# A change to a kernel

A Trainium2 kernel in raw Bass. Each change is traced through the code before it is run; then its result is given, and at the end why.

## The inputs

From the reference program:

~~~python
D_MODEL = 1024
BATCH = 1
SEQ = 256
DEPTH = 2
GRID_W = 64
HEAD_DIM = 128
ATTN_WIDTH = D_MODEL
N_HEADS = ATTN_WIDTH // HEAD_DIM
N_KV_HEADS = 2
GROUP = N_HEADS // N_KV_HEADS
KV_WIDTH = N_KV_HEADS * HEAD_DIM
Q_BLOCK = 128
ROPE_THETA = 10000.0
ROPE_HALF = HEAD_DIM // 2
POOL_WINDOWS = (2, 4, 8, 16)
N_POOL_GROUPS = 4
POOL_WIDTH = D_MODEL // 2
POOL_GROUP_DIM = POOL_WIDTH // N_POOL_GROUPS
IN_COLS = ATTN_WIDTH + 2 * KV_WIDTH + POOL_WIDTH + 2 * D_MODEL
N_PEER_HEADS = 8
PEER_QUERY_DIM = 512
SUBKEY_DIM = PEER_QUERY_DIM // 2
N_KEYS = 128
N_EXPERTS = N_KEYS * N_KEYS
PEER_TOPK = 16
TOKEN_BLOCK = 128
N_ADA = 6
EPS = 1e-6
DEPTH_2 = 4
N_MIXERS = 3
HEAD_DIM_2 = 64
ROT_DIM = HEAD_DIM_2 // 4
ROPE_THETA_2 = 500000.0
NORM_EPS = 1e-6
D_FF = 4 * D_MODEL
DIFF_HEADS = D_MODEL // (2 * HEAD_DIM_2)
DIFF_QK_WIDTH = DIFF_HEADS * 2 * HEAD_DIM_2
DIFF_V_DIM = 2 * HEAD_DIM_2
DIFF_IN = 2 * DIFF_QK_WIDTH + DIFF_HEADS * DIFF_V_DIM
DENSE_Q_BLOCK = 128
MOBA_TOPK = 3
def setup_inputs(seed=0):
    out = dict(first_inputs(seed))
    for name, value in second_inputs(seed + 1).items():
        if name != "x":
            out[name + "_2"] = value
    return out
def setup_inputs(seed=0):
    import zlib
    import numpy as np
    out = dict(_drawn_inputs(seed))
    spreads = {}
    factors = {'q_norm_w': 8.0,
     'k_norm_w': 8.0,
     'pool_scale': 2.972,
     'mlp_norm_g_2': 3.204,
     'diff_lam_q2_2': 4.059,
     'diff_subln_g_2': 3.852,
     'swa_b_in_2': 25.668,
     'swa_sinks_2': 18.377,
     'final_norm_g_2': 7.86}
    for name, (base, spread) in spreads.items():
        noise = np.random.default_rng([zlib.crc32(name.encode()), seed]).standard_normal(out[name].shape)
        drawn = base * np.exp(spread * noise) if base else spread * noise
        out[name] = __import__('jax').numpy.asarray(drawn.astype(out[name].dtype))
    for name, factor in factors.items():
        out[name] = (out[name] * factor).astype(out[name].dtype)
    return out
~~~

## The kernel

This version passes the check below. Parts that the changes do not touch are left out, as marked.

~~~python
from contextlib import ExitStack
import concourse.bass as bass
import numpy as np
from concourse import mybir
F32 = mybir.dt.float32
F32R = mybir.dt.float32r
I32 = mybir.dt.int32
U32 = mybir.dt.uint32
ALU = mybir.AluOpType
ACT = mybir.ActivationFunctionType
AX = mybir.AxisListType.X
P = 128
D = 1024
S = 256
NT = S // P
KC = D // P
UC = 512
RING = 4
# ... lines 19 to 21 left out
EPS = 1e-6
# ... lines 23 to 27 left out
NKEY = 128
# ... lines 29 to 31 left out
NSET = 4
# ... lines 33 to 105 left out
DIFF = Mixer(16, 2, 128, 2048, 2, 1, 16, 0.125, "causal")
# ... lines 107 to 113 left out
    def __init__(self, ring=RING):
        self.ring = ring
        self.unit = 0
        self.lin = 0
        self.tr = 0
        self.norm = 0
        self.xn = 0
# ... lines 121 to 125 left out
        self.slot = [0] * ring
# ... lines 127 to 138 left out
SWA_HIGH_AT = {13: 0, 15: 1, 16: 2, 17: 3}
SPREAD_AT = {3: 1, 6: 2, 9: 3}
O_HIGH_AT = {5: 0, 7: 1, 9: 2, 12: 3}
# ... lines 142 to 146 left out
    at, n = {}, [0] * RING
    for u, slot in FIRST_UNITS + LATER_UNITS:
        n[slot] += 1
        at[u] = (slot, 16 * n[slot])
    return at
UNIT_AT = unit_table()
# ... lines 153 to 160 left out
def program(nc, T, out):
    with ExitStack() as ctx:
        def sb(name, shape, dt=F32):
            return ctx.enter_context(nc.sbuf_tensor(name, shape, dt))
        def sem(name):
            return ctx.enter_context(nc.semaphore(name))
# ... lines 167 to 171 left out
        ident = cst("ident")
        x = sb("x_res", [P, NT, D])
        xn = sb("xn", [P, NT, D])
        xT_at = nc.sbuf_base
        xT = sb("xT", [P, KC, S])
        tokb_at = nc.sbuf_base
        tokb = sb("tokb", [P, NT, D])
        proj_at = nc.sbuf_base
        proj = sb("proj", [P, NT, 4096])
        ring_at = nc.sbuf_base
        ring = sb("ring", [P, RING, KC, UC])
        vbuf_at = nc.sbuf_base
        vbuf = sb("vbuf", [P, GB, D])
        rowb = sb("rowb", [P, 2, D])
        prow = sb("prow", [P, P])
        pcol = sb("pcol", [P, P])
        modc = sb("modc", [P, 48])
        cact = sb("cact", [P, KC])
        aff = sb("aff", [P, 4, KC])
        wrow = sb("wrow", [P, 4, P])
        st = sb("st", [P, 64])
        sm = sb("sm", [P, 2, NT, S])
        pr = sb("pr", [P, 2, NT, S])
# ... lines 195 to 217 left out
        lin = ctx.enter_context(nc.psum_tensor("lin", [P, 4, 512], F32))
        psT = ctx.enter_context(nc.psum_tensor("psT", [P, 2, 512], F32))
        psS = ctx.enter_context(nc.psum_tensor("psS", [P, 2, 512], F32))
        ubuf = proj[:, :, :].rearrange("p t (b d) -> p (t b) d", d=D)
        poolw = vbuf[:, 0:4, :]
        qkT = vbuf[:, 4:8, :].rearrange("p b (h s) -> p (b h) s", s=S)
        mT = pT[:, :, :, :].rearrange("p a b s -> p (a b) s")
        mixT = xn[:, 0, :].rearrange("p (g s) -> p g s", s=S)
        pool_tmp = sm[:, :, :, :].rearrange("p a b s -> p a (b s)")
        qTx = sm[:, :, :, :].rearrange("p a b s -> p (a b) s")
        skT = pT[:, 0, :, :].rearrange("p a (b k) -> p (a b) k", k=NKEY)
        x_row = psT[:, :, :].rearrange("p b n -> p (b n)")
        topb = rope_t[:, :, :].rearrange("p a (b n) -> p a b n", b=2)
        skn = ring[:, 2, 0:2, :].rearrange("p j (q d) -> p j q d", q=2)
# ... lines 232 to 269 left out
        mix_at = [[proj[:, t, 0:4 * UC].rearrange("p (k n) -> p k n", n=UC) for t in range(2)],
                  [vbuf[:, 4 + 2 * t:6 + 2 * t, :].rearrange("p b (k n) -> p (b k) n", n=UC) for t in range(2)]]
        mix_sums = modc[:, 0:4 * NMIX]
        ada_acc = rope_t[:, :, :].rearrange("p (a b) n -> p a (b n)", a=2)
# ... lines 274 to 299 left out
        def part(p, which, kind, w):
# ... lines 301 to 308 left out
        mix_ld = [sem(f"next_mix_slot_loaded{i}") for i in range(2)]
        s_par = sem("params_loaded")
        s_poolw = sem("pool_weights_loaded")
        ld = [sem(f"ring_slot_loaded{i}") for i in range(RING)]
        x_ready = sem("x_ready")
        n_sq = sem("norm_squares")
        n_rec = sem("norm_reciprocal")
        n_rstd = sem("norm_rstd")
        xn_ready = sem("xn_ready")
        tr_done = sem("transposed")
        tr_used = sem("transposes_copied")
        lin_done = sem("linear_done")
        lin_used = sem("linear_copied")
# ... lines 322 to 324 left out
        s_ada = sem("ada_done")
        acc_ready = sem("ada_partial_sums_ready")
# ... lines 327 to 336 left out
        pv_done = sem("heads_done")
        pv_used = sem("heads_copied")
        pl_mm = sem("pool_matmuls")
# ... lines 340 to 345 stand in the diff
        q_done = sem("peer_query_done")
        q_used = sem("peer_query_copied")
        ps_done = sem("peer_scores_done")
        ps_used = sem("peer_scores_copied")
        idx_ready = sem("expert_indices_ready")
        u_ld = [sem(f"u_rows_landed{i}") for i in range(GB)]
        v_ld = [sem(f"v_set_landed{i}") for i in range(NSET)]
        u_free = sem("u_buffer_free")
        v_free = sem("v_set_free")
# ... lines 355 to 393 left out
        go = sem("layer_go")
        waits_met = sem("waits_met")
        cleared = [ld, sk_ld, mix_ld, [s_par, s_wide, s_poolw, x_ready, n_sq, n_rec, n_rstd,
# ... lines 397 to 403 stand in the diff
                   achain]]
        def wait_loop(eng, s, value, alone=False):
            eng.wait_ge(s, value)
            if alone and not isinstance(value, int):
                eng.sem_inc(waits_met, 1)
        def layer_end(eng, l):
            eng.sem_inc(arrive, 1)
# ... lines 411 to 413 left out
        def _(sp):
            def unit(u, src, *free):
# ... lines 416 to 420 left out
                sp.dma_start((raw_unit(slot) if u[0] == "in" or u in FIRST_ADA else ring[:, slot, :, :].rearrange("p k n -> p (k n)"))
                             .rearrange("p (k n) -> p k n", k=KC), src).then_inc(ld[slot], 16)
# ... lines 423 to 438 left out
            for l in range(DEPTH):
# ... lines 440 to 478 left out
                sp.dma_start(poolw, T["w_pool_o"][l].rearrange("(k p) n -> p k n", p=P)).then_inc(s_poolw, 16)
                unit(("w", 0), cols_of(T["w_out"][l], 0, UC), lin_done, 8)
                unit(("w", 1), cols_of(T["w_out"][l], UC, UC))
                def query_load(h, j, first):
                    if first:
                        sp.wait_ge(*summed(10 + j))
                    else:
                        wait_loop(sp, q_done, 2 * h - 2)
                    sp.dma_start(ring[:, j, :, :], cols_of(T["w_query"][l], h * UC, UC)
# ... lines 488 to 514 stand in the diff
                        keys_load(2 * hp + j, j, False)
                sp.wait_ge(v_free, NSET * 2 * PH)
                sp.dma_start(ring[:, 0, :, :], cols_of(T["w_in"][l + 1] if l + 1 < DEPTH else T["diff_w_in_2"][0], 0, UC)).then_inc(in0_ld, 16)
                if l + 1 == DEPTH:
# ... lines 519 to 524 left out
                sp.sem_inc(go, 1)
            C = Counts(RING2)
            C.slot[0] = -1
            for i, m in enumerate(MIXERS2):
# ... lines 529 to 559 left out
                with sp.Fori(0, 3) as r:
                    for k, src in enumerate((down[2 * r], up[2 * r + 2], down[2 * r + 1], up[2 * r + 3])):
                        wait_loop(sp, lo_ready, 16 * r + NPC * (u0 + k - RING2 + 1))
                        at = (u0 + k) % RING2
# ... lines 564 to 573 left out
        def _(pe):
            def tr_group(C, srcs):
                if C.tr >= 2:
                    pe.wait_ge(tr_used, C.tr - 1)
                for n, src in enumerate(srcs):
                    mm = pe.transpose(psT[:, C.tr % 2, n * P:(n + 1) * P], src, ident)
                mm.then_inc(tr_done, 1)
                C.tr += 1
            def tr_all(C, buf):
                for k in range(0, KC, 2):
                    tr_group(C, [buf[:, t, (k + b) * P:(k + b + 1) * P] for b in range(2) for t in range(NT)])
            def norm(C):
                C.norm += 1
                C.xn += 2
                pe.wait_ge(xn_ready, C.xn)
                tr_all(C, xn)
# ... lines 590 to 599 left out
            def linear_by_k(C, lhs, kc, rhs, at):
                pair = 2 * (C.lin % 2)
                if C.lin >= 2:
                    pe.wait_ge(lin_used, C.lin - 1)
                for k in range(kc):
                    at(k)
                    for t in range(NT):
                        mm = pe.matmul(lin[:, pair + t, :], lhs[:, k, t * P:(t + 1) * P], rhs[:, k, :],
                                       start=(k == 0), stop=(k == kc - 1))
                C.lin += 1
                mm.then_inc(lin_done, 1)
# ... lines 611 to 706 left out
            def mix_sum(n, first=False):
                q = n if first else SUM_AT["mix", n]
                acc = ada_acc[:, q % 2, :]
                pe.wait_ge(pre_acc if first else acc_ready, q + 1)
                done = pre_sum if first else s_ada
                for j in range(4):
                    mm = pe.matmul(psS[:, 0, 256 + 4 * n + j:256 + 4 * n + j + 1], acc[:, j * P:(j + 1) * P],
                                   cst("iota")[:, 1:2], start=True, stop=True, skip_group_check=True)
                mm.then_inc(done, 1)
            def ada_sum(n):
                q = SUM_AT["ada", n]
                pe.wait_ge(acc_ready, q + 1)
                acc = ada_acc[:, q % 2, :]
                row = {4: psS[:, 1, :], 5: psT[:, 1, :], 10: psS[:, 1, :], 11: psS[:, 1, :]}
                if n in row:
                    mm = pe.matmul(row[n], ones, acc, start=True, stop=True)
                else:
                    for j in range(4):
                        mm = pe.matmul(psS[:, 0, 4 * n + j:4 * n + j + 1], acc[:, j * P:(j + 1) * P], ones[:, 0:1],
                                       start=True, stop=True)
                mm.then_inc(s_ada, 1)
# ... lines 728 to 730 left out
            with pe.Fori(0, DEPTH) as l:
# ... lines 732 to 736 left out
                def sums_in(n):
                    def at(p):
                        if p == 2 and 1 <= n < 5:
                            ada_sum(3 + n)
                        if p == 3 and n == 7:
                            ada_sum(8)
# ... lines 743 to 769 left out
                pe.wait_ge(lin_used, C.lin)
# ... lines 771 to 774 left out
                def token_group(g):
                    tr_group(C, [tokb[:, t, (2 * g + b) * P:(2 * g + b + 1) * P] for b in range(2) for t in range(NT)])
# ... lines 777 to 779 left out
                def heads_at(k):
                    if k % 2 == 0:
                        pe.wait_ge(tr_used, tr0 + k // 2 + 1)
                    elif k < 4:
                        token_group(2 + k // 2)
# ... lines 785 to 824 stand in the diff
                        wait_loop(pe, ps_used, h)
                        wait_loop(pe, q_used, 2 * h)
                        wait_loop(pe, sk_used, h)
# ... lines 828 to 834 stand in the diff
                    b = (2, 3, 0, 1)[part]
                    if part == 0:
                        wait_loop(pe, sk_used, h + 1)
                    if part == 2:
                        wait_loop(pe, q_used, 2 * h + 1)
                    for k in range(KC):
                        mm = pe.matmul(psS[:, 1, (b % 2) * S:(b % 2 + 1) * S], ring[:, j, k, b * P:(b + 1) * P],
                                       xT[:, k, :], start=(k == 0), stop=(k == KC - 1))
                    if part % 2:
                        mm.then_inc(q_done, 1)
                def key_scores(h):
                    wait_loop(pe, q_used, 2 * h + 2)
                    for t in range(NT):
                        for q in range(2):
                            for c in range(2):
                                mm = pe.matmul(psS[:, 1, (2 * t + q) * NKEY:(2 * t + q + 1) * NKEY],
                                               qTx[:, 2 * q + c, t * P:(t + 1) * P], skT[:, 2 * q + c, :],
                                               start=(c == 0), stop=(c == 1))
                    mm.then_inc(ps_done, 1)
                def indices_by_pair(c, cb):
                    wait_loop(pe, ri_ready, c + 1)
                    if isinstance(c, int) and c == 1:
                        pe.wait_ge(it_used, 1)
                    pe.matmul(idx_at(cb), rep_i[:, cb % 2, :], cst("g16"), start=True, stop=True,
                              skip_group_check=True).then_inc(it_done, 1)
# ... lines 860 to 866 left out
                def expert_sum(h, j, t, ahead=True, asked=False, last=False):
# ... lines 868 to 870 left out
                    for s in range(NSET):
# ... lines 872 to 879 left out
                        if not last or t == 0:
                            mm.then_inc(v_free, 1)
                        elif s == NSET - 1:
                            mm.then_inc(last_sum, 1)
                        if asked and s < 2:
                            query_rows(h + 2, j, 2 * s)
# ... lines 886 to 903 stand in the diff
                indices_by_pair(1, 1)
                with pe.Fori(0, PH // 2 - 1) as hp:
                    for j in range(2):
                        weights_by_pair(2 * hp + j, j, 0)
                        query_keys(2 * hp + 2 + j, j)
# ... lines 909 to 919 left out
            pe.transpose(psT[:, 0, 0:80], rows2[0:80, :], ident[0:80, 0:80]).then_inc(p_tr, 1)
            pe.wait_ge(p_col, 1)
            def row_groups(C, first, used=None):
                if used is None:
                    pe.wait_ge(x_ready, 1)
# ... lines 925 to 935 left out
            def linear_piece(cols, p):
                pair = 2 * (C.lin % 2)
# ... lines 938 to 951 left out
            for i, m in enumerate(MIXERS2):
                if i == 0:
                    row_groups(C, 0)
                tr0, lin0 = C.tr - 2, C.lin
# ... lines 956 to 1075 left out
        def _(act):
            chain = [0]
            def link(ins):
                chain[0] += 1
                ins.then_inc(achain, 1)
                act.wait_ge(achain, chain[0])
# ... lines 1082 to 1099 left out
            def attention(C, m, beside=None):
                for i in range(m.nsub + 2):
# ... lines 1102 to 1111 left out
                    if i < m.nsub:
# ... lines 1113 to 1120 left out
                        for t in range(NT):
                            if m.join == 1:
                                to = pr[:, g % 2, t, 0:m.keys(t)]
                            else:
                                to = pair_exp(i, t)[:, 0:m.keys(t)]
                            low = (st[:, 12 + 2 * (g % 2) + t:13 + 2 * (g % 2) + t] if m is SWA else smax[:, g % 2, t:t + 1])
                            a = act.activation(to, sm[:, g % 2, t, 0:m.keys(t)], ACT.Exp, bias=low, scale=-1.0,
                                               accum_out=esum[:, i, t:t + 1])
# ... lines 1129 to 1138 left out
            with act.Fori(0, DEPTH) as l:
# ... lines 1140 to 1143 left out
                def first_high(n, p):
                    slot, landed = UNIT_AT["in", n] if n else (0, None)
# ... lines 1146 to 1158 left out
                for n in range(8):
# ... lines 1160 to 1165 left out
                    act.wait_ge(lin_done, C.lin + 1)
                    pair = 2 * (C.lin % 2)
                    a = act.activation(proj[:, :, n * UC:(n + 1) * UC], lin[:, pair:pair + 2, :],
                                       ACT.Copy if n < 4 else ACT.Sigmoid)
                    a.then_inc(lin_used, 1)
                    C.lin += 1
                    if n == 2:
                        act.wait_ge(lin_used, 3)
                        for t in range(NT):
                            for h in range(NQ1 + NKV1):
                                i = 10 * t + h
                                a = act.activation(square_scrap(i), proj[:, t, h * P:(h + 1) * P], ACT.Square,
                                                   accum_out=st[:, 24 + i:25 + i])
                        a.then_inc(hd_sq, 1)
                    if n == 4:
                        act.wait_ge(pl_mm, 1)
                        act.activation(mT.rearrange("p a s -> p (a s)"), x_row, ACT.Copy).then_inc(pl_cp, 1)
                    if n == 5:
                        act.wait_ge(pl_mm, 2)
                        act.wait_ge(p_col, 1)
                        for g in range(NPG):
                            a = act.activation(mixT[:, g, :], psT[:, g // 2, (g % 2) * S:(g % 2 + 1) * S], ACT.Copy, scale=pcol[:, 72 + g:73 + g])
# ... lines 1188 to 1196 stand in the diff
                    for half in range(2):
                        wait_loop(act, q_done, 2 * h + half + 1)
                        lo = 2 - 2 * half
                        act.activation(qTx[:, lo:lo + 2, :].rearrange("p a s -> p (a s)"), psS[:, 1, :], ACT.Copy).then_inc(q_used, 1)
                def token_rows(t):
                    act.activation(x_row, tokb[:, t, :], ACT.Copy).then_inc(xr_ready, 1)
                def gate_exp(h, j, t):
                    cb = NT * j + t
                    wait_loop(act, idx_ready, (h - j) * 2 + cb + 1)
                    act.activation(eg[:, cb, :], tops[:, cb, :], ACT.Exp, bias=nmx[:, cb, :],
                                   accum_out=ers[:, cb, 0:1]).then_inc(gate_ready, 1)
                def hidden_gelu(h, j, t):
# ... lines 1209 to 1217 stand in the diff
                    for j in range(2):
                        hidden_gelu(2 * hp + j, j, 0)
                        token_rows(1)
                        gate_exp(2 * hp + j, j, 1)
                        query_copies(2 * hp + 2 + j)
# ... lines 1223 to 1259 left out
            def high(kind="flat", w=D):
                q0 = NPC * C.unit
                slot, landed = C.next_slot()
                high_at(slot, landed, q0, kind, w, first=(q0 == 0))
            def high_with_xT(C, gains, kind="flat", w=D):
                q0 = NPC * C.unit
                slot, landed = C.next_slot()
# ... lines 1267 to 1364 left out
        def _(dve):
            chain = [0]
            def link(ins):
                chain[0] += 1
                ins.then_inc(dchain, 1)
                dve.wait_ge(dchain, chain[0])
# ... lines 1371 to 1398 left out
            def tr_copy(C, dst, scale=None, shift=None, bank=None):
                dve.wait_ge(tr_done, C.tr + 1)
                for b in range(2):
                    src = (psT[:, C.tr % 2, :] if bank is None else bank)[:, b * S:(b + 1) * S]
                    if scale is None:
                        ins = dve.tensor_copy(dst(b), src)
                    elif shift is None:
                        ins = dve.tensor_scalar(dst(b), src, scale(b), None, ALU.mult)
                    else:
                        ins = dve.tensor_scalar(dst(b), src, scale(b), shift(b), ALU.mult, ALU.add)
                ins.then_inc(tr_used, 1)
                C.tr += 1
            def tr_all(C, scale=None, shift=None):
                for k in range(0, KC, 2):
                    tr_copy(C, lambda b: xT[:, k + b, :],
                            None if scale is None else (lambda b: scale[:, k + b:k + b + 1]),
                            None if shift is None else (lambda b: shift[:, k + b:k + b + 1]))
            def residual_unit(C, gates, n):
                dve.wait_ge(lin_done, C.lin + 1)
                pair = 2 * (C.lin % 2)
                for t in range(NT):
                    xs = x[:, t, n * UC:(n + 1) * UC]
                    tmp = xn[:, t, n * UC:(n + 1) * UC]
                    link(dve.tensor_tensor(tmp, lin[:, pair + t, :], gates[:, n * UC:(n + 1) * UC], ALU.mult))
                    ins = dve.tensor_tensor(xs, xs, tmp, ALU.add)
                ins.then_inc(lin_used, 1)
                C.lin += 1
                if n == 1:
                    dve.wait_ge(lin_used, C.lin)
                    dve.sem_inc(x_ready, 1)
                    C.x += 1
# ... lines 1430 to 1554 left out
            def first_xT(C, g):
# ... lines 1556 to 1562 left out
                dve.wait_ge(tr_used, C.tr)
                dve.sem_inc(xf_ready, 1)
# ... lines 1565 to 1568 left out
            def partial_sums(acc, w, ready, half=None):
                if half != 1:
                    link(dve.tensor_scalar(acc, w[0], cact[:, 0:1], None, ALU.mult))
                for k in {None: range(1, KC), 0: range(1, KC // 2), 1: range(KC // 2, KC)}[half]:
                    ins = dve.scalar_tensor_tensor(out=acc, in0=w[k], scalar=cact[:, k:k + 1], in1=acc,
                                                   op0=ALU.mult, op1=ALU.add)
                    if k < KC - 1:
                        link(ins)
                    else:
                        ins.then_inc(ready, 1)
            def ada_unit(n, half=None):
                q = SUM_AT["ada", n]
                slot, landed = UNIT_AT["ada", n]
                src = raw_unit(slot).rearrange("p (k n) -> p k n", k=KC)
                if half != 1:
                    dve.wait_ge(ld[slot], landed)
# ... lines 1585 to 1595 stand in the diff
                    dve.wait_ge(s_ada, SUM_AT["ada", 9] + 1)
                sums = psS[:, 0, lo:lo + 16] if a else mix_sums[:, :]
                link(dve.tensor_tensor(modc[:, lo:lo + 16], sums, pcol[:, lo:lo + 16], ALU.add))
                link(dve.tensor_scalar(aff[:, a, :], modc[:, lo + 8:lo + 16], 1.0, None, ALU.add))
                link(dve.tensor_tensor(aff[:, a, :], aff[:, a, :], pcol[:, w:w + 8], ALU.mult))
            def gate_row(a, half, src):
                dve.wait_ge(s_ada, SUM_AT["ada", 6 * a + 4 + half] + 1)
# ... lines 1603 to 1615 left out
            dve.sem_inc(x_done, 2)
            with dve.Fori(0, DEPTH) as l:
# ... lines 1618 to 1687 left out
                dve.sem_inc(qk_ready, 1)
# ... lines 1689 to 1696 left out
                    gqa_columns(C, GQA, b)
                dve.wait_ge(lin_used, C.lin)
                attention(C, GQA)
                dve.wait_ge(pv_used, C.out)
# ... lines 1701 to 1738 stand in the diff
                def top16(src, work, n, v, iu):
                    link(dve.max(v[:, 0:8], src))
                    link(dve.max_index(iu[:, 0:8], v[:, 0:8], src))
                    link(dve.match_replace(work, v[:, 0:8], src, -3e38))
                    link(dve.max(v[:, 8:16], work))
                    link(dve.max_index(iu[:, 8:16], v[:, 8:16], work))
                def topk(h, j, t):
                    for part in range(4):
                        topk_part(h, j, t, part)
# ... lines 1748 to 1754 stand in the diff
                    if part < 2:
                        q = part
                        top16(topb[:, 2 * t + q, 0, :], topb[:, 2 * t + q, 1, :], NKEY, vals[:, q, :], idxu[:, q, :])
# ... lines 1758 to 1765 left out
                    if part == 2:
                        link(dve.tensor_copy(idxf[:, :, :], idxu[:, :, :]))
                        link(dve.tensor_tensor(m(0), down(vals[:, 0, :]), along(vals[:, 1, :]), ALU.add))
                        if not (isinstance(h, int) and h < 2):
                            wait_loop(dve, v_free, h * 8 + (4 * t - 8), alone=True)
# ... lines 1771 to 1784 left out
                    dve.sem_inc(idx_ready, 1)
# ... lines 1786 to 1789 left out
                                      ALU.mult).then_inc(ri_ready, 1)
                def along8(a):
                    return a.rearrange("p (a k) -> p a k", a=1).to_broadcast([P, 8, TOPK])
# ... lines 1793 to 1799 stand in the diff
                    c = (h - j) * 2 + cb
                    wait_loop(dve, xr_ready, c + 1)
                    for k in range(TOPK):
                        n = 16 * cb + k
                        wait_loop(dve, u_ld[n % GB], l * LANDED + (h - j) * 64 + 16 * (n // GB + 1))
# ... lines 1805 to 1810 stand in the diff
                    restart_chain()
                    link(dve.reciprocal(ers[:, cb, 1:2], ers[:, cb, 0:1]))
                    wait_loop(dve, gelu_ready, c + 1)
# ... lines 1814 to 1821 left out
                def stationaries(h, j, t):
                    cb = NT * j + t
                    c = (h - j) * 2 + cb
                    if not (isinstance(h, int) and h == 0):
                        wait_loop(dve, v_free, h * 8 + 4 * t)
                    wait_loop(dve, wt_done, c + 1)
                    grid = [P, 4, 4, 32]
                    dve.tensor_tensor(wst[:, cb % 2, :, :].rearrange("p (b s) n -> p b s n", b=4),
                                      cst("m32").rearrange("p (a s n) -> p a s n", a=1, s=4).to_broadcast(grid),
# ... lines 1831 to 1843 stand in the diff
                    stationaries(j, j, t)
                with dve.Fori(1, PH // 2 - 1) as hp:
                    for j in range(2):
                        for t in range(NT):
                            dots(2 * hp + j, j, t)
# ... lines 1849 to 2130 left out
~~~

## The check

Each version is built for the chip and then run in the instruction-level simulator with its race detector on. The run must end, and the outputs must be finite and agree with the reference within bounds. A version can fail by a data race, a semaphore race, a deadlock, NaN or inf, wrong values, a read of memory that it has not written, or a refusal by the build. The simulator fills memory that was never written with NaN and refuses most reads of bytes that still belong to an earlier tile. The race detector takes semaphore waits and drains, with what follows from them, as order. Queue order serves between TensorE's matmuls and transposes, except in the row-tile case below; on another engine it does not order a compute instruction's write after an earlier compute instruction's read, whatever the distance. It also counts as data races, when nothing orders them, two engines on one PSUM bank and 32-partition quadrant, reads included; two matmuls from different row tiles of one tiling mode into one bank and quadrant; and two Pool instructions in which different Q7 cores both read or both write the same 16 partitions, the cores being counted from each operand's start partition. A wait on an engine's compute instruction covers its earlier compute instructions. Most reads of SBUF or PSUM bytes last written under another tensor's name are refused, padding included.

## Change 1, to the kernel above

~~~diff
--- before.py
+++ after.py
@@ -340,6 +340,11 @@
         pl_cp = sem("pool_copied")
         tok_ready = sem("attention_rows_ready")
         merged_ready = sem("merged_ready")
+        x0_ready = sem("first_tile_x_ready")
+        rec0_ready = sem("first_tile_reciprocal")
+        rstd0_ready = sem("first_tile_rstd")
+        ps0_done = sem("first_tile_scores_done")
+        ps0_used = sem("first_tile_scores_copied")
         sk_ld = [sem(f"sub_keys_loaded{i}") for i in range(2)]
         sk_done = sem("sub_keys_transposed")
         sk_used = sem("sub_keys_copied")
@@ -397,7 +402,7 @@
                    xn_ready, tr_done, tr_used, lin_done, lin_used, p_tr, p_col, s_ada,
                    acc_ready, qk_ready, hn_sq, hn_rs, sc_done, sc_used, sm_max,
                    ex_done, pn_done, pt_copied, pt_done, pv_done, pv_used, pl_mm, pl_cp, tok_ready,
-                   merged_ready, sk_done, sk_used, q_done, q_used, ps_done, ps_used,
+                   merged_ready, x0_ready, rec0_ready, rstd0_ready, ps0_done, ps0_used, sk_done, sk_used, q_done, q_used, ps_done, ps_used,
                    idx_ready, u_free, v_free, h_ready, xr_ready, gate_ready, gelu_ready,
                    s_m8, ri_ready, it_done, it_used, rw_ready, wt_done, wst_ready,
                    rl_done, a_done, hi_ready, lo_ready, pc_used, xh_ready, xf_ready, xl_ready, lo3_ready, hd_sq, gate_read,
@@ -488,27 +493,26 @@
                                  if isinstance(h, int) else
                                  T["w_query"][l].rearrange("(k p) (h n) -> h p k n", p=P, n=UC)[h]).then_inc(ld[j], 16)
                 def keys_load(h, j, first):
-                    if first:
-                        sp.wait_ge(lin_done, 13)
-                    else:
+                    if not first:
                         wait_loop(sp, sk_done, h - 1)
-                    sp.dma_start(skn[:, j, :, :], T["sub_keys"][l].rearrange("h q n d -> h n q d")[h]).then_inc(sk_ld[j], 16)
+                    sp.dma_start((pr if first else skn)[:, j, :, :], T["sub_keys"][l].rearrange("h q n d -> h n q d")[h]).then_inc(sk_ld[j], 16)
                 def mix_load(n, *free):
                     sp.wait_ge(*free)
                     for t in range(2):
                         sp.dma_start(mix_at[n % 2][t], cols_of(T["ada_w"][1 - l], n * UC, UC)[:, 4 * t:4 * t + 4, :]).then_inc(mix_ld[n % 2], 16)
                 mix_load(0, pv_done, GQA.nout)
                 mix_load(1, pv_done, GQA.nout)
+                for j in range(2):
+                    keys_load(j, j, True)
                 mix_load(2, acc_ready, SUM_AT["mix", 0] + 1)
                 ada(10, lin_done, 9)
                 mix_load(3, acc_ready, SUM_AT["mix", 1] + 1)
                 ada(11, lin_done, 10)
                 for j in range(2):
                     query_load(j, j, True)
-                for j in range(2):
-                    keys_load(j, j, True)
                 sp.wait_ge(s_ada, len(SUMS))
                 sp.dma_start(m8[:, :], T["consts"][:, CRES:CW]).then_inc(s_m8, 16)
+                sp.wait_ge(lin_done, 18)
                 with sp.Fori(1, PH // 2) as hp:
                     for j in range(2):
                         query_load(2 * hp + j, j, False)
@@ -785,40 +789,78 @@
                 def first_mixes(k):
                     if k == 2:
                         mix_sum(0)
+                    if k == 4:
                         mix_sum(1)
-                def last_sums(k):
-                    if k == 2:
-                        ada_sum(11)
                 for n in range(2):
                     slot, landed = UNIT_AT["o", n]
                     pe.wait_ge(ld[slot], landed)
                     linear_by_k(C, xT, KC, ring[:, slot, :, :], heads_at if n == 0 else first_mixes)
-                tr1 = C.tr
-                def first_merged(k):
-                    if k == 0:
-                        mix_sum(2)
-                        ada_sum(10)
+                def half_linear(bank, t, lhs, kc, rhs, at=None):
+                    for k in range(kc):
+                        if at is not None:
+                            at(k)
+                        mm = pe.matmul(lin[:, bank, :], lhs[:, k, t * P:(t + 1) * P], rhs[:, k, :],
+                                       start=(k == 0), stop=(k == kc - 1))
+                    C.lin += 1
+                    mm.then_inc(lin_done, 1)
+                def row_group(bank, src):
+                    for n in range(4):
+                        mm = pe.transpose(bank[:, n * P:(n + 1) * P], src(n), ident)
+                    mm.then_inc(tr_done, 1)
+                    C.tr += 1
+                def merged_rows(t):
+                    for g in range(2):
+                        pe.wait_ge(merged_ready, 2 * t + g + 1)
+                        row_group(psT[:, g, :], lambda n: tokb[:, t, (4 * g + n) * P:(4 * g + n + 1) * P])
+                def normed_rows(t, bank):
+                    C.xn += 1
+                    pe.wait_ge(xn_ready, C.xn)
+                    for g in range(2):
+                        row_group(bank(g), lambda n: xn[:, 1 - t, (4 * g + n) * P:(4 * g + n + 1) * P])
+                def rows_back(t):
+                    for g in range(2):
+                        row_group(lin[:, g, :], lambda n: xT[:, 4 * g + n, t * P:(t + 1) * P])
+                def out_columns(u):
+                    slot, landed = UNIT_AT["w", u]
+                    pe.wait_ge(ld[slot], landed)
+                    return ring[:, slot, :, :]
+                def copied_from(tr):
+                    def at(k):
+                        if k % 4 == 0:
+                            pe.wait_ge(tr_used, tr + k // 4 + 1)
+                    return at
+                def second_gate(k):
                     if k == 2:
-                        pe.wait_ge(merged_ready, 1)
-                        token_group(0)
-                        token_group(1)
-                def rest_merged(k):
-                    if k % 2 == 0:
-                        pe.wait_ge(tr_used, tr1 + k // 2 + 1)
-                    elif k == 3:
-                        pe.wait_ge(merged_ready, 2)
-                        token_group(2)
-                        token_group(3)
+                        ada_sum(11)
+                def first_query(t):
+                    for b in range(4):
+                        for k in range(KC):
+                            mm = pe.matmul(psS[:, 1, b * P:(b + 1) * P], ring[:, 0, k, b * P:(b + 1) * P],
+                                           xT[:, k, t * P:(t + 1) * P], start=(k == 0), stop=(k == KC - 1))
+                    mm.then_inc(q_done, 1)
+                def first_scores(t):
+                    pe.wait_ge(q_used, t + 1)
+                    for q in range(2):
+                        for c in range(2):
+                            mm = pe.matmul(psS[:, 1, (2 * t + q) * NKEY:(2 * t + q + 1) * NKEY],
+                                           qTx[:, 2 * q + c, t * P:(t + 1) * P], skT[:, 2 * q + c, :],
+                                           start=(c == 0), stop=(c == 1))
+                    mm.then_inc(ps_done if t else ps0_done, 1)
+                lin0, tr1 = C.lin, C.tr
                 pe.wait_ge(s_poolw, 16)
-                linear_by_k(C, mixT, 4, poolw[:, :, 0:UC], lambda k: None)
-                linear_by_k(C, mixT, 4, poolw[:, :, UC:2 * UC], first_merged)
-                for n in range(2):
-                    slot, landed = UNIT_AT["w", n]
-                    pe.wait_ge(ld[slot], landed)
-                    linear_by_k(C, xT, KC, ring[:, slot, :, :], rest_merged if n == 0 else last_sums)
+                pe.wait_ge(lin_used, lin0 - 1)
+                half_linear(0, 0, mixT, 4, poolw[:, :, 0:UC])
+                mix_sum(2)
+                half_linear(1, 0, mixT, 4, poolw[:, :, UC:2 * UC])
+                ada_sum(10)
+                pe.wait_ge(lin_used, lin0)
+                half_linear(2, 1, mixT, 4, poolw[:, :, 0:UC])
+                merged_rows(0)
+                pe.wait_ge(lin_used, lin0 + 2)
+                half_linear(0, 0, xT, KC, out_columns(0), copied_from(tr1))
+                half_linear(1, 0, xT, KC, out_columns(1), second_gate)
+                half_linear(3, 1, mixT, 4, poolw[:, :, UC:2 * UC])
                 mix_sum(3)
-                norm(C)
-                pe.wait_ge(tr_used, C.tr)
                 def query_keys(h, j):
                     wait_loop(pe, sk_ld[j], 16 if isinstance(h, int) and h < 2 else (h - j) * 8 + 16)
                     if not (isinstance(h, int) and h == 0):
@@ -828,7 +870,7 @@
                     for q in range(2):
                         for c in range(2):
                             mm = pe.transpose(psS[:, 1, (2 * q + c) * NKEY:(2 * q + c + 1) * NKEY],
-                                              skn[:, j, q, c * P:(c + 1) * P], ident)
+                                              (pr if isinstance(h, int) and h < 2 else skn)[:, j, q, c * P:(c + 1) * P], ident)
                     mm.then_inc(sk_done, 1)
                     wait_loop(pe, ld[j], (h - j) * 8 + 16 * (QBASE[j] + 1))
                 def query_rows(h, j, part):
@@ -886,18 +928,35 @@
                             query_rows(h + 2, j, 2 * s + 1)
                             if s == 1:
                                 key_scores(h + 2)
-                pe.sem_inc(v_free, NSET)
-                for h in range(2):
-                    query_keys(h, h)
-                    for half in range(2):
-                        query_rows(h, h, 2 * half)
-                        query_rows(h, h, 2 * half + 1)
-                        if h == 0:
-                            for k in range(0, KC, 4):
-                                tr_group(C, [xT[:, k + b, half * P:(half + 1) * P] for b in range(4)])
-                        elif half == 0:
-                            indices_by_pair(0, 0)
-                    key_scores(h)
+                normed_rows(0, lambda g: psT[:, g, :])
+                query_keys(0, 0)
+                pe.wait_ge(sk_used, 1)
+                pe.wait_ge(tr_used, tr1 + 4)
+                first_query(0)
+                tr2 = C.tr
+                merged_rows(1)
+                first_scores(0)
+                pe.wait_ge(lin_used, lin0 + 5)
+                rows_back(0)
+                pe.wait_ge(lin_used, lin0 + 6)
+                half_linear(2, 1, xT, KC, out_columns(0), copied_from(tr2))
+                half_linear(3, 1, xT, KC, out_columns(1))
+                pe.sem_inc(v_free, NSET - 1)
+                indices_by_pair(0, 0)
+                pe.wait_ge(tr_used, C.tr)
+                normed_rows(1, lambda g: lin[:, g, :])
+                C.norm += 1
+                pe.wait_ge(ps0_used, 1)
+                pe.wait_ge(tr_used, C.tr)
+                first_query(1)
+                rows_back(1)
+                first_scores(1)
+                query_keys(1, 1)
+                pe.sem_inc(v_free, 1)
+                for part in range(4):
+                    query_rows(1, 1, part)
+                key_scores(1)
+                pe.wait_ge(tr_used, C.tr)
                 pe.wait_ge(lin_used, C.lin)
                 for b in range(4):
                     mm = pe.matmul(lin[:, b, :], ident, cst("zero"), start=True, stop=False, skip_group_check=True)
@@ -1188,9 +1247,16 @@
                         a.then_inc(pl_cp, 1)
                 attention(C, GQA)
                 act.activation(st[:, 11:12], cst("iota")[:, 0:1], ACT.Sqrt)
-                C.x += 1
-                act.wait_ge(tr_used, 4 + 5 + 4 + 4)
-                norm(C)
+                def norm_row(t, ready, rec, rstd):
+                    act.wait_ge(*ready)
+                    act.activation(tokb[:, t, :], x[:, t, :], ACT.Square, accum_out=st[:, t:t + 1]).then_inc(n_sq, 1)
+                    act.wait_ge(*rec)
+                    act.activation(st[:, 4 + t:5 + t], st[:, 2 + t:3 + t], ACT.Sqrt).then_inc(rstd, 1)
+                act.wait_ge(tr_used, 4 + 5 + 4 + 2)
+                norm_row(0, (x0_ready, 1), (rec0_ready, 1), rstd0_ready)
+                def first_query_copy(t):
+                    act.wait_ge(q_done, t + 1)
+                    act.activation(qTx[:, :, t * P:(t + 1) * P], psS[:, 1, :].rearrange("p (b n) -> p b n", b=4), ACT.Copy).then_inc(q_used, 1)
                 def query_copies(h):
                     wait_loop(act, sk_done, h + 1)
                     act.activation(skT.rearrange("p a k -> p (a k)"), psS[:, 1, :], ACT.Copy).then_inc(sk_used, 1)
@@ -1209,9 +1275,17 @@
                     cb = NT * j + t
                     wait_loop(act, h_ready, ((h - j) * 2 + cb) * 16 + 16)
                     act.activation(gel[:, cb, :], hdot[:, cb, :], ACT.Gelu).then_inc(gelu_ready, 1)
-                query_copies(0)
-                act.wait_ge(tr_used, 6 * KC // 2 + 1)
+                act.wait_ge(sk_done, 1)
+                act.activation(skT.rearrange("p a k -> p (a k)"), psS[:, 1, :], ACT.Copy).then_inc(sk_used, 1)
+                act.wait_ge(merged_ready, 4)
+                first_query_copy(0)
+                act.wait_ge(tr_used, 4 + 5 + 4 + 8)
                 token_rows(0)
+                norm_row(1, (x_ready, 1), (n_rec, 2), n_rstd)
+                C.norm += 1
+                C.xn += 2
+                C.x += 1
+                first_query_copy(1)
                 query_copies(1)
                 gate_exp(0, 0, 0)
                 with act.Fori(0, PH // 2 - 1) as hp:
@@ -1585,11 +1659,12 @@
                     if q >= 2:
                         dve.wait_ge(s_ada, q - 1)
                 partial_sums(ada_acc[:, q % 2, :], [src[:, k, :] for k in range(KC)], acc_ready, half)
-            def next_mix_unit(n):
+            def next_mix_unit(n, half=None):
                 q = SUM_AT["mix", n]
-                dve.wait_ge(mix_ld[n % 2], 32 * (n // 2 + 1))
-                dve.wait_ge(s_ada, q - 1)
-                partial_sums(ada_acc[:, q % 2, :], [mix_at[n % 2][k // 4][:, k % 4, :] for k in range(KC)], acc_ready)
+                if half != 1:
+                    dve.wait_ge(mix_ld[n % 2], 32 * (n // 2 + 1))
+                    dve.wait_ge(s_ada, q - 1)
+                partial_sums(ada_acc[:, q % 2, :], [mix_at[n % 2][k // 4][:, k % 4, :] for k in range(KC)], acc_ready, half)
             def mod_columns(a, w):
                 lo = 24 * a
                 if a:
@@ -1701,38 +1776,80 @@
                 tr_all(C)
                 next_mix_unit(0)
                 next_mix_unit(1)
-                def merge(n):
+                def gated(n):
                     dve.wait_ge(lin_done, C.lin + 1)
-                    pair = 2 * (C.lin % 2)
-                    half = n % 2
-                    cols = slice(half * UC, (half + 1) * UC)
-                    gc = (2048 if n < 2 else 3072) + half * UC
+                    cols = slice(n * UC, (n + 1) * UC)
                     for t in range(NT):
-                        to = tokb[:, t, cols] if n < 2 else pool_tmp[:, t, :]
-                        ins = dve.tensor_tensor(to, lin[:, pair + t, :], proj[:, t, gc:gc + UC], ALU.mult)
+                        ins = dve.tensor_tensor(tokb[:, t, cols], lin[:, 2 * n + t, :], proj[:, t, 2048 + n * UC:2048 + (n + 1) * UC], ALU.mult)
                     ins.then_inc(lin_used, 1)
                     C.lin += 1
-                    if n >= 2:
+                def merge(t, u):
+                    dve.wait_ge(lin_done, C.lin + 1)
+                    cols = slice(u * UC, (u + 1) * UC)
+                    dve.tensor_tensor(pool_tmp[:, u, :], lin[:, 2 * t + u, :], proj[:, t, 3072 + u * UC:3072 + (u + 1) * UC],
+                                      ALU.mult).then_inc(lin_used, 1)
+                    C.lin += 1
+                    dve.wait_ge(lin_used, C.lin)
+                    dve.tensor_tensor(tokb[:, t, cols], tokb[:, t, cols], pool_tmp[:, u, :], ALU.add).then_inc(merged_ready, 1)
+                def residual_row(t, u):
+                    dve.wait_ge(lin_done, C.lin + 1)
+                    cols = slice(u * UC, (u + 1) * UC)
+                    link(dve.tensor_tensor(xn[:, 1 - t, cols], lin[:, 2 * t + u, :], rowb[:, 0, cols], ALU.mult))
+                    dve.tensor_tensor(x[:, t, cols], x[:, t, cols], xn[:, 1 - t, cols], ALU.add).then_inc(lin_used, 1)
+                    C.lin += 1
+                    if u == 1:
                         dve.wait_ge(lin_used, C.lin)
-                        for t in range(NT):
-                            ins = dve.tensor_tensor(tokb[:, t, cols], tokb[:, t, cols], pool_tmp[:, t, :], ALU.add)
-                        ins.then_inc(merged_ready, 1)
-                        for k in range(4 * half, 4 * half + 4, 2):
-                            tr_copy(C, lambda b: xT[:, k + b, :])
-                merge(0)
+                        dve.sem_inc(x_ready if t else x0_ready, 1)
+                def norm_row(t):
+                    dve.wait_ge(n_sq, 2 + t + 1)
+                    link(dve.tensor_scalar(st[:, 2 + t:3 + t], st[:, t:t + 1], 1.0 / D, EPS, ALU.mult, ALU.add))
+                    link(dve.reciprocal(st[:, 2 + t:3 + t], st[:, 2 + t:3 + t]))
+                    dve.sem_inc(n_rec if t else rec0_ready, 1)
+                    dve.wait_ge(*((n_rstd, 2) if t else (rstd0_ready, 1)))
+                    dve.tensor_scalar(xn[:, 1 - t, :], x[:, t, :], st[:, 4 + t:5 + t], None, ALU.mult).then_inc(xn_ready, 1)
+                def row_columns(t, bank):
+                    for g in range(2):
+                        dve.wait_ge(tr_done, C.tr + 1)
+                        dve.tensor_copy(xT[:, 4 * g:4 * g + 4, t * P:(t + 1) * P],
+                                        bank(g).rearrange("p (k n) -> p k n", k=4)).then_inc(tr_used, 1)
+                        C.tr += 1
+                def scaled_columns(t, bank):
+                    for g in range(2):
+                        dve.wait_ge(tr_done, C.tr + 1)
+                        for n in range(4):
+                            k = 4 * g + n
+                            ins = dve.tensor_scalar(xT[:, k, t * P:(t + 1) * P], bank(g)[:, n * P:(n + 1) * P], aff[:, 1, k:k + 1],
+                                                    modc[:, 24 + k:25 + k], ALU.mult, ALU.add)
+                        ins.then_inc(tr_used, 1)
+                        C.tr += 1
+                def rows_back(t):
+                    for g in range(2):
+                        dve.wait_ge(tr_done, C.tr + 1)
+                        dve.tensor_copy(tokb[:, t, g * UC:(g + 1) * UC], lin[:, g, :]).then_inc(tr_used, 1)
+                        C.tr += 1
+                psT_bank = lambda g: psT[:, g, :]
+                lin_bank = lambda g: lin[:, g, :]
+                gated(0)
                 next_mix_unit(2)
-                ada_unit(10)
-                merge(1)
-                merge(2)
+                ada_unit(10, 0)
+                gated(1)
+                ada_unit(10, 1)
+                merge(0, 0)
+                merge(0, 1)
                 gate_row(1, 0, psS[:, 1, :])
-                merge(3)
-                ada_unit(11)
-                residual_unit(C, rowb[:, 0, :], 0)
-                next_mix_unit(3)
+                ada_unit(11, 0)
+                row_columns(0, psT_bank)
+                merge(1, 0)
+                ada_unit(11, 1)
+                next_mix_unit(3, 0)
+                residual_row(0, 0)
+                next_mix_unit(3, 1)
                 gate_row(1, 1, psS[:, 1, :])
-                residual_unit(C, rowb[:, 0, :], 1)
-                norm(C)
-                tr_all(C, aff[:, 1, :], modc[:, 24:32])
+                residual_row(0, 1)
+                norm_row(0)
+                scaled_columns(0, psT_bank)
+                merge(1, 1)
+                row_columns(1, psT_bank)
                 dve.wait_ge(s_ada, len(SUMS))
                 link(dve.tensor_copy(mix_sums[:, :], psS[:, 0, 256:256 + 4 * NMIX]))
                 dve.sem_inc(u_free, GB)
@@ -1748,7 +1865,11 @@
                 def topk_part(h, j, t, part):
                     cb = NT * j + t
                     restart_chain()
-                    if t == 0 and part == 0:
+                    if isinstance(h, int) and h == 0 and part == 0:
+                        dve.wait_ge(ps_done if t else ps0_done, 1)
+                        link(dve.tensor_copy(topb[:, 2 * t:2 * t + 2, 0, :], psS[:, 1, 2 * t * NKEY:(2 * t + 2) * NKEY].rearrange("p (a n) -> p a n", n=NKEY)))
+                        dve.sem_inc(ps_used if t else ps0_used, 1)
+                    elif t == 0 and part == 0:
                         wait_loop(dve, ps_done, h + 1)
                         link(dve.tensor_copy(topb[:, :, 0, :], psS[:, 1, :].rearrange("p (a n) -> p a n", n=NKEY)))
                         dve.sem_inc(ps_used, 1)
@@ -1793,7 +1914,7 @@
                 def take_indices(c, cb):
                     wait_loop(dve, it_done, c + 1)
                     dve.tensor_copy(eidxT[:, cb % 4, :], idx_at(cb)).then_inc(it_used, 1)
-                def dots(h, j, t, ahead=True, ranked=True, plan=None):
+                def dots(h, j, t, ahead=True, ranked=True, plan=None, rows_after=None):
                     if plan is None:
                         plan = [[(h + 1, 1 - j, t, part)] if ranked else [] for part in range(4)]
                     cb = NT * j + t
@@ -1805,6 +1926,8 @@
                         dve.tensor_tensor_reduce(ubuf[:, n % GB, :], ubuf[:, n % GB, :], x_row, 1.0, 0.0,
                                                  ALU.mult, ALU.add, hdot[:, cb, k:k + 1]).then_inc(h_ready, 1)
                         if k in (3, 7, 11):
+                            if rows_after == k:
+                                rows_back(1)
                             for part in plan[k // 4]:
                                 topk_part(*part)
                     wait_loop(dve, gate_ready, c + 1, alone=True)
@@ -1831,13 +1954,18 @@
                                       w_at(cb).rearrange("p (b s n) -> p b s n", b=4, s=4).to_broadcast(grid),
                                       ALU.mult).then_inc(wst_ready, 1)
                 dve.wait_ge(s_m8, 16)
-                for t in range(NT):
-                    for k in range(0, KC, 4):
-                        tr_copy(C, lambda b: tokb[:, t, (k + 2 * b) * P:(k + 2 * b + 2) * P])
                 topk(0, 0, 0)
+                rows_back(0)
+                residual_row(1, 0)
                 take_indices(0, 0)
-                dots(0, 0, 0, plan=[[(0, 0, 1, 0), (0, 0, 1, 1)], [(0, 0, 1, 2), (0, 0, 1, 3)],
-                                    [(1, 1, 0, 0), (1, 1, 0, 1)], [(1, 1, 0, 2), (1, 1, 0, 3)]])
+                residual_row(1, 1)
+                norm_row(1)
+                C.norm += 1
+                C.xn += 2
+                C.x += 1
+                scaled_columns(1, lin_bank)
+                dots(0, 0, 0, plan=[[], [(0, 0, 1, 0), (0, 0, 1, 1)], [(0, 0, 1, 2), (0, 0, 1, 3)],
+                                    [(1, 1, 0, 0), (1, 1, 0, 1), (1, 1, 0, 2), (1, 1, 0, 3)]], rows_after=7)
                 stationaries(0, 0, 0)
                 for j, t in ((0, 1), (1, 0), (1, 1)):
                     dots(j, j, t)
~~~

### Trace

1. Hunks in order.
   - Five semaphores are added and put in `cleared`.
   - SP: the first two key loads go to `pr` without the `lin_done` 13 wait, and `lin_done` 18 is waited before the loop.
   - PE: the pool and out products become eight half products in `lin` banks 0-3. Row transposes use `psT` and `lin`, and the first query and scores run per token tile in `psS` bank 1. `v_free` is given as 3 + 1.
   - Key transposes for h < 2 read `pr`.
   - ACT: the norm runs per tile, with per-tile query copies into `qTx`.
   - DVE: `next_mix_unit` gains halves. Merge, residual, norm and column copies are per tile, and `xn` is indexed `1 - t`.
   - DVE: `topk_part` handles h = 0 per tile. `dots` gets `rows_after`, and tile 1's residual and norm come after `topk(0,0,0)`.

2. Keys in `pr`. `pr[:, j, :, :]` is [128, 2, 256], the shape of `skn[:, j]`. The loads follow two `mix_load` waits on `pv_done, GQA.nout`, so attention's reads of `pr` are over. PE waits `sk_ld` 16 before the transposes. Any topk scratch alias on `pr` would be in left-out lines.

3. Later keys use `skn` in ring slot 2. `lin_done` counts 8 input units, 2 heads units (10), pool halves 11, 12, 13, out halves 14, 15, pool half 16, out halves 17, 18. The wait on 18 covers every ring read of `w`. `query_load(2)` waits `q_done` 2, which is `first_query(1)`; h = 3 waits 4.

4. `lin` on DVE. The order is gated 9, 10; merge(0,0) 11; (0,1) 12; (1,0) 13; residual(0,0) 14; (0,1) 15; merge(1,1) 16; residual(1,0) 17; (1,1) 18. The PE banks are 0, 1, 2, 0, 1, 3, 2, 3, and DVE reads `2*t+u` = 0, 1, 2, 0, 1, 3, 2, 3. They match.

5. Is each bank free before its write?
   - Banks 0/1 for 11, 12 wait `lin_used` 9 (`gated(0)`), and bank 2 waits 10.
   - Out halves 14, 15 wait 12, and bank 3 for 16 is covered by 10.
   - `rows_back(0)` into banks 0/1 waits 15, and 17, 18 wait 16.
   - `normed_rows(1)` into 0/1 waits `tr_used` 21, and `rows_back(1)` waits 23.
   - The later zeroing waits 25 and `lin_used` 18. No PE/DVE pair meets in one bank.

6. Transposes. The old ACT wait 4+5+4+4 = 17 puts the base at 13. `merged_rows(0)` gives 14, 15; normed(0) 16, 17; merged(1) 18, 19; back(0) 20, 21; normed(1) 22, 23; back(1) 24, 25. DVE consumes in that order: `row_columns(0)`, `scaled_columns(0)`, `row_columns(1)`, `rows_back(0)`, `scaled_columns(1)`, then `rows_back(1)` at k = 7. `psT` reuse is held by `copied_from(tr1)` (15) and `tr1 + 4` (17). ACT's write of `x_row` over both `psT` banks waits 21, past the last DVE read at 19.

7. Ada and mix order. PE issues mix 0, mix 1, mix 2, ada 10, ada 11, mix 3, and DVE produces the same order. Mix 3 at `half=0` waits `s_ada, q - 1`, meaning the sum two before, ada 10, which is already issued. `ada_sum(11)` overwrites `psS` bank 1 only after `acc_ready`, which DVE gives after `gate_row(1, 0)` has read it. `ada_sum(11)` waits only on `ada_unit(11, 1)`, which comes after merge(1,0) on lin 13, so there is no cycle.

8. `xn`. `mixT` is `xn[:, 0]` and PE reads it through lin 16. `residual_row(0, u)` writes `xn[:, 1]`. `residual_row(1, 0)` writes `xn[:, 0]` after `merge(1, 1)` waited 16. Closed by the index `1 - t`.

9. `sm`. `pool_tmp` and `qTx` share it. `first_query_copy(0)` follows `act.wait_ge(merged_ready, 4)`, the last add. On DVE, merge(1,0) rewrites `pool_tmp[:, 0]` after merge(0,0)'s add read it. The Trainium skill does not accept adjacency for a same-engine read-after-write, and the check wants order here too. merge(0,1)'s wait on its own `lin_used` covers that earlier add. For `pool_tmp[:, 1]`, the linked `ada_unit(11, 0)` lies between.

10. `xT`. `row_columns(0)` overwrites tile 0 after `lin_done` 12, past the heads products. `scaled_columns(0)` follows 15. `row_columns(1)` follows 16, and lin 10 was the last tile-1 reader. `scaled_columns(1)` follows 18. `first_query(0)` waits `tr_used` 17, and `first_query(1)` waits 23.

11. `tokb`. ACT's square scrap in `tokb[:, 0]` waits 15, after the transposes of that row. DVE's `rows_back(0)` comes after DVE waited `n_sq` 3. The scrap in `tokb[:, 1]` follows the wait on 21, and `rows_back(1)` follows `n_sq` 4. `token_rows(1)` follows `hidden_gelu` (`h_ready` 16), later than k = 7. The first norm's `n_sq` increments are left out; `2 + t + 1` fits two per norm, as `C.xn += 2` does.

12. Norm semaphores. `xn_ready` goes 3 then 4, and PE's `C.xn` goes 3, 4. Tile 0 has its own three semaphores. Tile 1 uses `x_ready` 1, `n_rec` 2, `n_rstd` 2. No wait has two possible sources.

13. `psS` bank 1.
    - Key transposes follow `xn_ready` 3, so `gate_row(1, 1)` has finished.
    - `first_query(0)` waits `sk_used` 1, and scores(0) wait `q_used` 1.
    - `first_query(1)` waits `ps0_used`, which DVE gives after a linked copy, and scores(1) wait `q_used` 2.
    - `query_keys(1, 1)` waits `ps_used` 1, and its `query_rows` wait `sk_used` 2 and `q_used` 3.
    - ACT's `query_copies(1)` waits `q_done` 3, 4.

    Block order is plain 0..3 in both the product and `qTx[:, b, t]`, so the values agree. `topb` shares `rope_t` with `ada_acc`, and DVE's wait on `len(SUMS)` precedes it.

14. Is there a cycle at `dots(0,0,0)`? PE's `indices_by_pair(0, 0)` needs only `topk(0,0,0)`, and `take_indices` follows `residual_row(1, 0)`, whose product PE issued earlier. At k = 7 `rows_back(1)` needs PE after `scaled_columns(1)`, already done. `topk_part(0,0,1,0)` then waits `ps_done` 1, given by scores(1) on ACT's `q_used` 2. ACT gets there through `token_rows(0)` and `norm_row(1)`, both met. `ps_used` 1 frees `query_keys(1, 1)`, and `ps_done` 2 is needed only at k = 11. The last `v_free` follows `query_keys(1, 1)`, which needs eight `u` rows. The Pool issue order is left out, but only a fourth `v` set issued ahead of those rows could block.

15. `v_free` and `poolw`. `NSET - 1` is given after PE waited `lin_used` 16, so all reads of `poolw` are complete although `sem_inc` itself marks no completion. `u_free` follows merge(1,1), the last reader of the gates in `proj`, through a link.

16. Weighing. No printed line gives a fault. The riskiest access is the `xn` and `lin` reuse while tile 1 is unfinished, closed by `merge(1, 1)`'s wait on 16 and PE's wait on `lin0 + 6`. What remains is hidden scratch aliases on `pr`, `xn` or `rowb` during the early `topk`. The forecast is a pass.

Verdict before the run: it passes the check (chance of passing: 77 in 100).

### Result

The version failed with a data race.

~~~text
RaceCondition: Single-core race (core 0)
WRITE(pr) without proper synchronization with prior op READ(pr) which is PE instruction #787, but this WRITE is only synchronized with PE instructions through #786. The current op is SDMA packets on SWDGE queue 0 (qPoolDynamic) engines 0,1,2,3,4,5,6,7,8,9,10,11,12,13,14,15 (#39 on engine 0).
Prior Instruction I-1762 :  PE Matmult wait:S[sub_keys_copied]>=1 out=[dt.float32@psS_set+512:[[1024, 128], [1, 128]]] in=[dt.float32@const_set:[[4136, 128], [1, 128]], dt.float32@pr_set+512:[[1024, 128], [1, 128]]] start_tensor_calc=True stop_tensor_calc=True is_transpose=True tile_size=(128, 128) tile_position=(0, 0) 
Current Instruction I-14050 :  PL DMACopy out=[dt.float32@pr_set:[[1024, 128], [1, 1024]]] in=[dt.float32@in_expert_v_set:[[1024, 32768], [1, 1024]], dt.uint32@pT_set+911:[[1024, 128], [1, 1]], R[Pool_last_index_14048]] queue=qPoolDynamic mode=Copy oob_is_err=True cce_op=AluOpType.bypass single_packet=False ant_dge_precooked=False  update:S[v_set_landed3]+=16
~~~

## Trying a fix

The Pool gather signalling `v_set_landed3` writes all of `pr`. PE #787 reads `pr` from offset 512, which is `pr[:, 1]`: it is the first transpose of `query_keys(1, 1)`, and the gather is ordered only through #786. The change moved the first keys into `pr` and released the last set by `pe.sem_inc(v_free, 1)` after these transposes. That increment is not a completion: PE has waited for `ps_used` 1, then for loads, but not for its own key transposes. The wait on `sk_used` 2 comes only inside the next `query_rows`. It must precede the release: ACT gives it after `sk_done` 2, hence after all four reads. The `NSET - 1` release also lacks a wait on products 17 and 18; DVE's waits likely order those sets' gathers, which the message does not accuse.

~~~diff
--- before.py
+++ after.py
@@ -953,4 +953,5 @@
                 first_scores(1)
                 query_keys(1, 1)
+                pe.wait_ge(sk_used, 2)
                 pe.sem_inc(v_free, 1)
                 for part in range(4):
~~~

ACT's second key copy follows `sk_done` 2, so waiting for it puts all four reads of `pr[:, 1]` before `v_free` reaches 4. No count changes. `query_rows(1, 1, 0)` already needs the same value, and ACT's `query_copies(1)` needs no `v_free`, so no cycle is added. The risk left is a fault that the race hid, in the left-out set placement or in the first dots and expert sums. Chance of passing: 80 in 100.

The patched version passed the check.

The run confirms that ordering the release after `sk_used` 2 ends the race in the check; the patched version was not run on a chip. It is a cure and keeps the change. The release now also waits for ACT's copy; a wait on `sk_done` 2 at the same place would follow the reads alone. The `NSET - 1` release passed unchanged; the order given for its gathers is a guess at left-out lines.

## Why change 1 failed

By the Trainium skill's page on PSUM, the sequencer waits only for earlier instructions to be dispatched, not completed, so the separate `pe.sem_inc(v_free, 1)` is no completion signal. Before the change these transposes read `skn`, so the early release of all sets guarded no key read.

A chip is exposed too: the increment can fire with the reads in flight, and the gathered rows could then replace sub-keys.

The trace in hindsight. Step 15 went wrong. It noted that "`sem_inc` itself marks no completion", yet tested that only for `poolw` under `NSET - 1` and never for the final `pe.sem_inc(v_free, 1)`.

Step 2 asked who had used `pr` before the key loads, but not who writes it after the key reads. Step 14 treated that last release only as a deadlock question, and step 16 reduced the rest to scratch aliases during the early `topk`.

Step 14 also misplaced `ps_done` 2. At k = 11 `plan[2]` holds only parts 2 and 3 of tile 1 for h = 0. The entry `(1, 1, 0, 0)`, which waits for `ps_done` 2, is in `plan[3]`, which the printed loop does not reach. The slip has no part in the failure.

The printed code gave the sign. One `pe.sem_inc(v_free, NSET)` before all query work became 3 + 1, with the last share held back until `query_keys(1, 1)`, the last reader of the keys in `pr`. That split suggests that one set lands in the borrowed buffer; the placement itself is in left-out lines, and the message shows it.

Step 15 also did not ask about products 17 and 18, which stand directly before the `NSET - 1` release with no wait on them in between. The patched version passed with that place unchanged, so the check found no race there.

To carry over. When a change moves a separate `sem_inc` that frees a buffer, or gives the buffer a new reader ahead of it, find what orders the last read before the new write. It may be a drain before the `sem_inc`, or a wait, before the `sem_inc` or on the writer's own path. That wait can be on a semaphore that the last reader or, for a compute read, a later compute instruction of its engine raises on completion, or that any engine raises after waiting for it. Issue order before the `sem_inc` does not show that the read is complete.
